# A change to a kernel

A Trainium2 kernel in Tile. Each change is traced through the code before it is run; then its result is given, and at the end why.

## The inputs

From the reference program:

~~~python
D_MODEL = 1024
BATCH = 1
SEQ = 512
DEPTH = 1
HEAD_DIM = 64
RWKV_HEADS = 4
RWKV_N = 64
RWKV_W = RWKV_HEADS * RWKV_N
RWKV_DECAY_RANK = 64
RWKV_AAA_RANK = 64
RWKV_GATE_RANK = 128
RWKV_LN_EPS = 64e-5
MLSTM_HEADS = 4
MLSTM_DV = 64
MLSTM_DK = 32
MLSTM_W = MLSTM_HEADS * MLSTM_DV
MLSTM_CONV = 4
MLSTM_CHUNK = 64
GATE_SOFTCAP = 15.0
SWA_Q_HEADS = 4
SWA_KV_HEADS = 2
SWA_WINDOW = 128
SWA_W = SWA_Q_HEADS * HEAD_DIM
SWA_KV_W = SWA_KV_HEADS * HEAD_DIM
FOX_HEADS = 4
FOX_W = FOX_HEADS * HEAD_DIM
ATTN_BLOCK = 128
REL_BUCKETS = 32
REL_MAX_DIST = 128
D_FF = 2816
FFN_CONV = 3
NORM_EPS = 1e-6
RWKV_SPLITS = (RWKV_W, RWKV_W, RWKV_W, RWKV_DECAY_RANK, RWKV_AAA_RANK, RWKV_GATE_RANK)
MLSTM_SPLITS = (2 * MLSTM_HEADS * MLSTM_DK, MLSTM_W, MLSTM_W, MLSTM_HEADS, MLSTM_HEADS)
SWA_SPLITS = (SWA_W, SWA_KV_W, SWA_KV_W)
FOX_SPLITS = (FOX_W, FOX_W, FOX_W, FOX_HEADS)
GROUP_SPLITS = (sum(RWKV_SPLITS), sum(MLSTM_SPLITS), sum(SWA_SPLITS), sum(FOX_SPLITS))
CHUNK = 64
def setup_inputs(seed=0):
    out = dict(first_inputs(seed))
    for name, value in second_inputs(seed + 1).items():
        if name != "x":
            out[name + "_2"] = value
    return out
def setup_inputs(seed=0):
    import zlib
    import numpy as np
    out = dict(_drawn_inputs(seed))
    spreads = {}
    factors = {'rwkv_w_up': 3.314,
     'rwkv_ln_b': 5.078,
     'mlstm_conv_b': 2.866,
     'mlstm_b_i': 8.0,
     'swa_sinks': 8.0,
     'ffn_conv_b': 4.006,
     'ffn1_norm_2': 8.0,
     'mix_norm_2': 3.45,
     'b_a_2': 61.751,
     'gla_out_norm_2': 64.0,
     'ffn2_norm_2': 31.92,
     'final_norm_2': 7.455}
    for name, (base, spread) in spreads.items():
        noise = np.random.default_rng([zlib.crc32(name.encode()), seed]).standard_normal(out[name].shape)
        drawn = base * np.exp(spread * noise) if base else spread * noise
        out[name] = jnp.asarray(drawn.astype(out[name].dtype))
    for name, factor in factors.items():
        out[name] = (out[name] * factor).astype(out[name].dtype)
    return out
~~~

## The kernel

This version passes the check below. Parts that the changes do not touch are left out, as marked.

~~~python
import math
from contextlib import ExitStack
import numpy as np
import concourse.bass as bass
import concourse.tile as tile
from concourse import mybir
F32 = mybir.dt.float32
F32R = mybir.dt.float32r
AF = mybir.ActivationFunctionType
ALU = mybir.AluOpType
AX = mybir.AxisListType
PSUM = bass.MemoryType.PSUM
P = 128
T = 512
DM = 1024
KD = DM // P
DFF = 2816
MF = DFF // P
EPS = 1e-6
ALL, LEFT, RIGHT = slice(0, T), slice(0, T // 2), slice(T // 2, T)
class Core:
    def __init__(self, tc, ctx, params, consts, bytes_, pcol, ccol, bcol):
        self.tc, self.nc = tc, tc.nc
        nc = tc.nc
        self.pcol, self.ccol, self.bcol = pcol, ccol, bcol
        pool = lambda name, bufs, space=None: ctx.enter_context(
            tc.tile_pool(name=name, bufs=bufs, **({"space": space} if space else {})))
        self.cp = pool("cp", 1)
        self.wst = pool("wst", 3)
        self.whi = pool("whi", 2)
        self.wlo = pool("wlo", 2)
        self.tmp = pool("tmp", 2)
        self.acc = pool("acc", 2, PSUM)
        self.par = self.cp.tile([P, params.shape[1]], F32, tag="par", name="par")
        nc.scalar.dma_start(self.par, params)
        self.con = self.cp.tile([P, consts.shape[1]], F32, tag="con", name="con")
        nc.scalar.dma_start(self.con, consts)
        self.byt = self.cp.tile([P, bytes_.shape[1]], mybir.dt.uint8, tag="byt", name="byt")
        self.x = self.cp.tile([P, KD, T], F32, tag="x", name="x")
        self.hh = self.cp.tile([P, KD, T], F32R, tag="hh", name="hh")
        self.hl = self.cp.tile([P, KD, T], F32R, tag="hl", name="hl")
    def load_bytes(self, bytes_, tp):
        n = bytes_.shape[1]
        for i, tag in enumerate("EH"):
            cols = slice(i * n // 2, (i + 1) * n // 2)
            t = tp.tile([P, n // 2], tag)
            self.nc.gpsimd.dma_start(t, bytes_[:, cols])
            self.nc.scalar.copy(self.byt[:, cols], t)
    def pc(self, name, i=0, n=1):
        o = self.pcol[name] + i
        return self.par[:, o:o + n]
    def cc(self, name):
        o, n = self.ccol[name]
        return self.con[:, o:o + n]
    def bc(self, name):
        o, n = self.bcol[name]
        return self.byt[:, o:o + n]
    def chunk_sums(self, out, x):
        self.nc.vector.tensor_tensor_scan(out, self.bc("reset"), x, 0.0, op0=ALU.mult, op1=ALU.add)
    def psum(self, name="acc"):
        return self.acc.tile([P, T], F32, tag="acc", name=name)
    def split(self, hi, lo, src, eng="act"):
        nc = self.nc
        if eng == "act":
            nc.scalar.copy(hi, src)
        else:
            nc.vector.tensor_copy(hi, src)
        nc.vector.tensor_sub(lo, src, hi.bitcast(F32))
    def stage(self, src):
        n = src.shape[1]
        st = self.wst.tile([P, 1024], F32, tag="st", name="st")[:, :n]
        self.nc.sync.dma_start(st, src)
        return st
    def load_split(self, hi, lo, src):
        self.split(hi, lo, self.stage(src).rearrange("p (a b) -> p a b", b=hi.shape[2]))
    def weights(self, src, hold=None):
        nc = self.nc
        n = src.shape[1]
        st = self.stage(src)
        if hold is None:
            hi = self.whi.tile([P, 1024], F32R, tag="hi", name="hi")[:, :n]
            lo = self.wlo.tile([P, 1024], F32R, tag="lo", name="lo")[:, :n]
            self.split(hi, lo, st)
            return lambda i: (hi[:, i * P:(i + 1) * P], lo[:, i * P:(i + 1) * P])
        for q in range(0, n, 512):
            r = slice(0, min(512, n - q))
            self.split(hold[q // 512][:, r], hold[2 + q // 512][:, r], st[:, q:min(q + 512, n)])
        c = lambda i: slice(i % 4 * P, i % 4 * P + P)
        return lambda i: (hold[i // 4][:, c(i)], hold[2 + i // 4][:, c(i)])
    def mm3(self, ps, w, act, i, start, stop):
        nc = self.nc
        (wh, wl), (ah, al) = w(i), act(i)
        nc.tensor.matmul(ps, wh, ah, start=start, stop=False)
        nc.tensor.matmul(ps, wl, ah, start=False, stop=False)
        nc.tensor.matmul(ps, wh, al, start=False, stop=stop)
    def mm(self, ps, w, act, order, start=True, stop=True):
        for n, i in enumerate(order):
            self.mm3(ps, w, act, i, start and n == 0, stop and n == len(order) - 1)
    def h_act(self, cols=slice(0, T)):
        return lambda i: (self.hh[:, i, cols], self.hl[:, i, cols])
    def rsqrt_cols(self, y, v):
        V, i32 = self.nc.vector, mybir.dt.int32
        t = self.tmp.tile([P, 16], F32, tag="rsq_t", name="rsq_t")[:, :v.shape[1]]
        V.tensor_scalar(t.bitcast(i32), v.bitcast(i32), 1, None, op0=ALU.logical_shift_right)
        V.tensor_scalar(y.bitcast(i32), t.bitcast(i32), -1.0, float(0x5F3759DF),
                        op0=ALU.mult, op1=ALU.add)
        for _ in range(3):
            V.scalar_tensor_tensor(t, y, -0.5, y, op0=ALU.mult, op1=ALU.mult)
            V.tensor_mul(t, t, v)
            V.scalar_tensor_tensor(y, t, 1.5, y, op0=ALU.add, op1=ALU.mult)
    def squares(self, a, src, first, cols=ALL, eng=None):
        nc = self.nc
        if first:
            nc.scalar.activation(a[:, cols], src, AF.Square)
            return
        s = self.tmp.tile([P, T], F32, tag="rms_sq", name="rms_sq")
        nc.scalar.activation(s[:, cols], src, AF.Square)
        (eng or nc.vector).tensor_add(a[:, cols], a[:, cols], s[:, cols])
    def rms(self, r, a, cols=ALL, psum=None):
        nc, psum = self.nc, psum or self.psum
        j0, j1 = cols.start // P, cols.stop // P
        n = j1 - j0
        pc = psum("rms_pc")
        for j in range(j0, j1):
            nc.tensor.matmul(pc[:, j - j0:j - j0 + 1], a[:, j * P:(j + 1) * P],
                             self.cc("ones")[:, 0:1], start=True, stop=True)
        v = self.tmp.tile([P, 4], F32, tag="rms_v", name="rms_v")[:, 0:n]
        nc.vector.tensor_scalar(v, pc[:, 0:n], 1.0 / DM, EPS, op0=ALU.mult, op1=ALU.add)
        rc = self.tmp.tile([P, 4], F32, tag="rms_rc", name="rms_rc")[:, 0:n]
        self.rsqrt_cols(rc, v)
        pb = psum("rms_pb")
        for j in range(n):
            nc.tensor.matmul(pb[:, j * P:(j + 1) * P], rc[:, j:j + 1].to_broadcast([P, P]),
                             self.cc("ident"), start=True, stop=True)
        if r is None:
            return pb[:, 0:n * P]
        nc.scalar.copy(r[:, cols], pb[:, 0:n * P])
    def new_r(self):
        self.r = self.tmp.tile([P, T], F32, tag="rms_r", name="rms_r", bufs=1)
        return self.r
    def new_a(self):
        return self.tmp.tile([P, T], F32, tag="rms_acc", name="rms_acc", bufs=1)
    def head_rsqrt(self, psum, sq, nh, mul, add, low=None, more=None):
        nc = self.nc
        n = len(sq)
        pick = self.cc("hsel") if nh == 2 else self.cc("ones")[:, 0:1]
        pc = psum("hr_pc")
        for j in range(4):
# ... lines 149 to 155 left out
        v = self.tmp.tile([P, 16], F32, tag="hr_v", name="hr_v")[:, :4 * n * nh]
        if low is None:
            nc.vector.tensor_scalar(v, pc[:, :4 * n * nh], mul, add, op0=ALU.mult, op1=ALU.add)
        else:
            nc.vector.tensor_scalar_max(v, pc[:, :4 * n * nh], low)
        rc = self.tmp.tile([P, 16], F32, tag="hr_rc", name="hr_rc")[:, :4 * n * nh]
        self.rsqrt_cols(rc, v)
        w = P // nh
        for i in range(n):
            pb = psum("hr_pb")
            for j in range(4):
                for a in range(nh):
                    o = (j * n + i) * nh + a
                    nc.tensor.matmul(pb[a * w:(a + 1) * w, j * P:(j + 1) * P],
                                     rc[:, o:o + 1].to_broadcast([P, w]),
                                     self.cc("ident"), start=True, stop=True)
            yield pb
    def prenorm_tile(self, gname, m, cols=ALL):
        nc = self.nc
        g = self.pc(gname, m)
        nc.scalar.activation(self.hh[:, m, cols], self.x[:, m, cols], AF.Copy, scale=g)
        nc.vector.scalar_tensor_tensor(self.hl[:, m, cols], self.x[:, m, cols], g,
                                       self.hh[:, m, cols].bitcast(F32),
                                       op0=ALU.mult, op1=ALU.subtract)
    def prenorm_half(self, gname):
        def between(cols):
            for m in range(KD):
                self.prenorm_tile(gname, m, cols)
        return between
    def prenorm(self, gname, psum=None):
        a = self.new_a()
        for m in range(KD):
            self.prenorm_tile(gname, m)
        for m in range(KD):
            self.squares(a, self.x[:, m, :], m == 0)
        self.rms(self.new_r(), a, psum=psum)
    def project(self, w_ap, idx, psum=None):
        w = self.weights(w_ap[idx])
        ps = (psum or self.psum)("proj")
        self.mm(ps, w, self.h_act(), range(KD))
        return ps
class Segment:
    def __init__(self, c, ctx, name):
        self.c = c
        pool = lambda n, **k: ctx.enter_context(c.tc.tile_pool(name=name + n, bufs=1, **k))
        self.sp = pool("s")
        self.pp = ctx.enter_context(c.tc.tile_pool(name=name + "p", bufs=6, space=PSUM))
        self.turn = 0
    def psum(self, name="ps"):
        return self.pp.tile([P, T], F32, tag="ps", name=name)
    def slot(self, tag, dtype=F32):
        return self.sp.tile([P, T], dtype, tag=tag, name=tag)
    def small(self, tag, shape):
        return self.sp.tile(shape, F32, tag=tag, name=tag)
    def scratch(self, n=T):
        self.turn = (self.turn + 1) % 8
        return self.sp.tile([P, T + 2], F32, tag=f"t{self.turn}", name="t")[:, 0:n]
    def hold(self, tags):
        return [self.slot(t, F32R) for t in tags]
    def post(self, m, ps, cols, gname):
        c = self.c
        if m == 0:
            self.yt, self.a = [None] * KD, c.new_a()
        if cols.start == 0:
            self.yt[m] = self.slot(f"{self.ytag}{m}")
        c.nc.scalar.activation(self.yt[m][:, cols], ps[:, cols], AF.Copy, scale=c.pc(gname, m))
        c.squares(self.a, ps[:, cols], m == 0, cols)
    def residual(self, cols, gnext):
        c = self.c
        V = c.nc.vector
        r = c.rms(None, self.a, cols)
        for m in range(KD):
            t, x = self.yt[m][:, cols], c.x[:, m, cols]
            V.tensor_mul(t, t, r)
            V.tensor_add(x, x, t)
            c.prenorm_tile(gnext, m, cols)
    def next_rms(self, cols=ALL):
        c = self.c
        self.a = c.new_a()
        for m in range(KD):
            c.squares(self.a, c.x[:, m, cols], m == 0, cols, c.nc.gpsimd)
        c.rms(c.new_r(), self.a, cols)
    LEAD_HOLD = [[], [], [f"h{q}" for q in range(4)]]
    def lead_weights(self, w_up, idx, holds=LEAD_HOLD):
        return [self.c.weights(w_up[i], self.hold(h) if h else None) for i, h in zip(idx, holds)]
    def lead(self, w_up, idx, ws, more):
        c = self.c
        tiles = [(w, self.psum()) for w in ws]
        for cols in (LEFT, RIGHT):
            for k in range(KD):
                for w, ps in tiles:
                    c.mm3(ps[:, cols], w, c.h_act(cols), k, k == 0, k == KD - 1)
        res = {i: ps for i, (w, ps) in zip(idx, tiles)}
        res.update((i, c.project(w_up, i, self.psum)) for i in more)
        self.next_rms()
        return res
    def out_proj(self, w_out, act, order, holds, emit, between, after, started={}):
        c = self.c
        ws = {}
# ... lines 255 to 267 left out
        for cols in (LEFT, RIGHT):
# ... lines 269 to 273 left out
    def up(self, w_up, gate, ready):
        c = self.c
        V = c.nc.vector
# ... lines 277 to 286 left out
    CHUNKS = ((0, 8), (8, 16), (16, 22))
    def f_act(self, k0, cols):
        return lambda i: (self.fh[k0 + i][:, cols], self.fl[k0 + i][:, cols])
    def down_weights(self, w_down, m, n):
        k0, k1 = self.CHUNKS[n]
        return self.c.weights(w_down[m][:, k0 * P:k1 * P])
    def down_tile(self, w_down, m, ps, cols, ws=()):
        for n, (k0, k1) in enumerate(self.CHUNKS):
            w = ws[n] if n < len(ws) else self.down_weights(w_down, m, n)
            self.c.mm(ps[:, cols], w, self.f_act(k0, cols), range(k1 - k0), n == 0, n == 2)
    def held(self, w_down, m):
        c = self.c
        res = []
        for n in range(2):
            h, l = (t[:, 4 * n:4 * n + 4, RIGHT] for t in (c.hh, c.hl))
            c.load_split(h, l, w_down[m][:, 8 * n * P:8 * (n + 1) * P])
            res.append(lambda i, n=n: tuple(
                t[:, 4 * n + i // 2, T // 2 + i % 2 * P:T // 2 + (i % 2 + 1) * P]
                for t in (c.hh, c.hl)))
        k0, k1 = self.CHUNKS[2]
        res.append(c.weights(w_down[m][:, k0 * P:k1 * P], self.hold([f"h{q}" for q in range(4)])))
        return res
    def down(self, w_down, emit, between, after=lambda: None):
# ... lines 310 to 329 left out
def conv_gate(c, sg):
    nc = c.nc
    def gate(m, ps):
        g = sg.scratch(T + 2)
        nc.gpsimd.memset(g[:, 0:2], 0.0)
        nc.vector.tensor_mul(g[:, 2:T + 2], ps, c.r)
        s = sg.scratch()
        nc.scalar.activation(s, g[:, 0:T], AF.Copy, scale=c.pc("ffn_conv_w", m))
        for j in (1, 2):
            nc.vector.scalar_tensor_tensor(s, g[:, j:T + j], c.pc("ffn_conv_w", j * MF + m), s,
                                           op0=ALU.mult, op1=ALU.add)
        nc.scalar.activation(s, s, AF.Gelu_apprx_tanh, bias=c.pc("ffn_conv_b", m))
        return s
    return gate
def silu_gate(c, sg):
    def gate(m, ps):
        g = sg.scratch()
        c.nc.vector.tensor_mul(g, ps, c.r)
        c.nc.scalar.activation(g, g, AF.Silu)
        return g
    return gate
def add_half(c):
    def emit(m, ps, cols):
        x = c.x[:, m, cols]
        c.nc.vector.scalar_tensor_tensor(x, ps[:, cols], 0.5, x, op0=ALU.mult, op1=ALU.add)
    return emit
class Rwkv:
    def __init__(self, c, ctx, w_in, up, dram):
        self.c, self.w_in, self.up, self.dram = c, w_in, up, dram
        pool = lambda name, bufs, **k: ctx.enter_context(
            c.tc.tile_pool(name=name, bufs=bufs, **k))
        self.t1, self.t2 = pool("rw1", 1), pool("rw2", 2)
        self.psm = pool("rwps", 2, space=PSUM)
        self.psc = pool("rwpc", 1, space=PSUM)
        self.st = None
    def psum(self, name="ps"):
        return self.psm.tile([P, T], F32, tag="ps", name=name)
    def cpsum(self, name):
        return self.psc.tile([P, T], F32, tag="pc", name=name)
    def full(self, tag):
        return self.t1.tile([P, T], F32, tag=tag, name=tag)
    def work(self):
        return self.t2.tile([P, T + 1], F32, tag="w", name="w", bufs=8)
    def prepare(self, load):
        c = self.c
        nc, V, A, PE = c.nc, c.nc.vector, c.nc.scalar, c.nc.tensor
        psum, full = self.psum, self.full
        one_mu = self.t1.tile([P, 8], F32, tag="one_mu", name="one_mu")
        V.tensor_scalar(one_mu, c.pc("rwkv_mu", 0, 8), -1.0, 1.0, op0=ALU.mult, op1=ALU.add)
        one_ka = self.t1.tile([P, 2], F32, tag="one_ka", name="one_ka")
        V.tensor_scalar(one_ka, c.pc("rwkv_k_a", 0, 2), -1.0, 1.0, op0=ALU.mult, op1=ALU.add)
        z = [None] * 8
        for i in (6, 2, 3, 0, 1, 4, 5, 7):
            ps = c.project(self.w_in, i, psum if i in (3, 0) else None)
            zp = self.work()
            nc.gpsimd.memset(zp[:, 0:1], 0.0)
            V.tensor_mul(zp[:, 1:T + 1], ps, c.r)
            z[i] = c.x[:, i, :]
            t = self.work()[:, 0:T]
            A.activation(t, zp[:, 1:T + 1], AF.Copy, scale=one_mu[:, i:i + 1])
            V.scalar_tensor_tensor(z[i], zp[:, 0:T], c.pc("rwkv_mu", i), t,
                                   op0=ALU.mult, op1=ALU.add)
        load()
        A.activation(z[6][0:64, :], z[6][0:64, :], AF.Tanh)
        K0 = math.exp(-0.5)
        ar, sg, aa, kk, eb, sq = [], [], [], [], [], []
        for p in range(2):
            pw = psum("pw")
            PE.matmul(pw, self.up[0:64, p * P:(p + 1) * P], z[6][0:64, :], start=True, stop=True)
            ar.append(self.t1.tile([P, 2, T], F32, tag=f"ar{p}", name=f"ar{p}"))
            sg.append(ar[p][:, 0, :])
            A.activation(sg[p], pw, AF.Sigmoid, bias=c.pc("rwkv_w0", p))
            pa = psum("pa")
            PE.matmul(pa, self.up[64:128, p * P:(p + 1) * P], z[6][64:128, :], start=True, stop=True)
            aa.append(full(f"a{p}"))
            A.activation(aa[p], pa, AF.Sigmoid, bias=c.pc("rwkv_a0", p))
            kk.append(full(f"kk{p}"))
            V.tensor_scalar_mul(kk[p], z[2 + p], c.pc("rwkv_k_k", p))
            sq.append(self.work()[:, 0:T])
            A.activation(sq[p], kk[p], AF.Square)
        A.activation(z[7], z[7], AF.Sigmoid)
        kn = list(c.head_rsqrt(psum, sq, 2, 1.0, 0.0, low=1e-24))
        self.dec = self.t1.tile([P, 2, 8], F32, tag="dec", name="dec")
        for p in range(2):
            cs = self.work()[:, 0:T]
            c.chunk_sums(cs, sg[p])
            eb.append(ar[p][:, 1, :])
            A.activation(eb[p], cs, AF.Exp, scale=-K0)
            V.tensor_copy(self.dec[:, p, :], eb[p].rearrange("p (a b) -> p a b", b=64)[:, :, 63])
            V.tensor_mul(kk[p], kk[p], kn[p])
            V.tensor_sub(sg[p], cs, sg[p])
            A.activation(sg[p], sg[p], AF.Exp, scale=-K0)
            V.scalar_tensor_tensor(sg[p], kk[p], -1.0, sg[p], op0=ALU.mult, op1=ALU.mult)
            A.activation(cs, cs, AF.Exp, scale=K0)
            V.tensor_mul(kk[p], kk[p], aa[p])
            V.tensor_mul(kk[p], kk[p], cs)
            V.tensor_scalar(aa[p], aa[p], c.pc("rwkv_k_a", p), one_ka[:, p:p + 1],
                            op0=ALU.mult, op1=ALU.add)
            V.tensor_mul(aa[p], aa[p], z[2 + p])
            V.tensor_mul(eb[p], eb[p], z[p])
            V.tensor_mul(z[p], z[p], aa[p])
            V.tensor_mul(aa[p], aa[p], cs)
            brk = self.t1.tile([P, P], F32, tag="brk", name="brk")
            V.tensor_scalar_mul(brk, c.cc("bones"), c.pc("rwkv_r_k", p))
            pb = psum("pb")
            PE.matmul(pb, brk, z[p], start=True, stop=True)
            V.tensor_mul(z[p], pb, z[4 + p])
        self.ar, self.al, self.be, self.ka, self.rh, self.z = ar, sg, kk, aa, eb, z
        self.y = [z[6], z[2]]
        self.blocks = {}
        self.invert()
        self.pm = [[self.work()[:, 0:384].rearrange("p (a b) -> p a b", a=3) for _ in range(4)]
                   for _ in range(2)]
        self.xs = [self.t1.tile([P, 256], F32, tag=f"xs{p}", name=f"xs{p}") for p in range(2)]
        for t in self.pm[0] + self.pm[1] + self.xs:
            nc.gpsimd.memset(t, 0.0)
    def invert(self):
        c = self.c
        nc, V, A, PE = c.nc, c.nc.vector, c.nc.scalar, c.nc.tensor
        self.lt = self.t1.tile([P, 4, 2, 2, P], F32, tag="lt", name="lt")
# ... lines 450 to 463 left out
        down = self.dram.tile([8, 16 * 256], F32, tag="inv1", name="inv1")
# ... lines 465 to 480 left out
        self.inv = self.dram.tile([8, 4, 4 * 512], F32, tag="inv2", name="inv2")
        nc.gpsimd.dma_start(self.inv.rearrange("b j (s e) -> (b j s) e", s=4), inv)
    def local(self, j):
        c = self.c
        nc, V, A, PE = c.nc, c.nc.vector, c.nc.scalar, c.nc.tensor
        psum = self.psum
        tj = slice(j * P, (j + 1) * P)
        tile_ = lambda shape, tag, n=2: self.t2.tile(shape, F32, tag=tag, name=tag, bufs=n)
# ... lines 489 to 563 left out
    def chain(self, j):
        c = self.c
        nc, V, A, PE = c.nc, c.nc.vector, c.nc.scalar, c.nc.tensor
        tok, pm, zw = self.blocks.pop(j)
        if self.st is None:
            self.st = self.t2.tile([P, 2, P], F32, tag="st", name="st", bufs=3)
            nc.gpsimd.memset(self.st, 0.0)
        us = [self.t2.tile([P, P], F32, tag=f"u{p}", name=f"u{p}", bufs=1) for p in range(2)]
        before = []
        for ch in range(2):
# ... lines 574 to 581 left out
            sn = self.t2.tile([P, 2, P], F32, tag="st", name="st", bufs=3)
# ... lines 583 to 587 left out
            for p in range(2):
                V.scalar_tensor_tensor(sn[:, p, :], sn[:, p, :],
                                       self.dec[:, p, 2 * j + ch:2 * j + ch + 1], c.cc("bones"),
                                       op0=ALU.mult, op1=ALU.mult)
            self.st = sn
        py = self.cpsum("py")
        for p in range(2):
            for ch in range(2):
                t0 = j * P + 64 * ch
                PE.matmul(py[:, p * P + 64 * ch:p * P + 64 * ch + 64], before[ch][:, p, :],
                          self.rh[p][:, t0:t0 + 64], start=p == 0 and ch == 0, stop=False)
            for q, src in ((0, us[p]), (2, tok[p][:, 3, :])):
                for h in range(2):
                    PE.matmul(py[64 * h:64 * h + 64, p * P:(p + 1) * P], src[:, 64 * h:64 * h + 64],
                              pm[2 * p + h][:, q, :], start=False,
                              stop=p == 1 and q == 2)
        for p in range(2):
            A.copy(self.y[p][:, j * P:(j + 1) * P], py[:, p * P:(p + 1) * P])
    def steps(self):
        for j in range(4):
            yield from self.local(j)
            yield
            if j > 0:
                self.chain(j - 1)
                yield
        self.chain(3)
        yield
        self.finish()
        yield
    def finish(self):
        c = self.c
        nc, V, A, PE = c.nc, c.nc.vector, c.nc.scalar, c.nc.tensor
        sq, y = [], self.y
        for p in range(2):
            pmn = self.psum("pmn")
            PE.matmul(pmn, c.cc("bones"), y[p], start=True, stop=True)
            V.scalar_tensor_tensor(y[p], pmn, -1.0 / 64, y[p], op0=ALU.mult, op1=ALU.add)
            sq.append(self.work()[:, 0:T])
            A.activation(sq[p], y[p], AF.Square)
        for p, rs in enumerate(c.head_rsqrt(self.psum, sq, 2, 1.0 / 64, 64e-5)):
            V.tensor_mul(y[p], y[p], rs)
            V.tensor_scalar(y[p], y[p], c.pc("rwkv_ln_w", p), c.pc("rwkv_ln_b", p),
                            op0=ALU.mult, op1=ALU.add)
            V.tensor_add(y[p], y[p], self.z[p])
            pg = self.psum("pg")
            PE.matmul(pg, c.gup[:, p * P:(p + 1) * P], self.z[7], start=True, stop=True)
            V.tensor_mul(y[p], y[p], pg)
class Mixers:
    def __init__(self, c, ctx, w_in, spare):
        self.c, self.w_in = c, w_in
        pool = lambda name, bufs, **k: ctx.enter_context(
            c.tc.tile_pool(name=name, bufs=bufs, **k))
        self.mp = pool("mx", 1)
        self.psm = pool("mxps", 3, space=PSUM)
        self.b = spare
        self.half = self.mp.tile([P, 256], mybir.dt.bfloat16, tag="half", name="half")
        for i, n in enumerate(("ident", "above")):
            c.nc.gpsimd.tensor_copy(self.half[:, i * P:(i + 1) * P], c.cc(n))
        self.yb = [self.tile([P, T], f"yb{p}") for p in range(2)]
        self.yc = [self.tile([P, T], f"yc{p}") for p in range(2)]
    def psum(self, name="ps"):
        return self.psm.tile([P, T], F32, tag="ps", name=name)
    def tile(self, shape, tag, bufs=1):
        return self.mp.tile(shape, F32, tag=tag, name=tag, bufs=bufs)
    def scratch(self):
        return self.tile([P, T + 3], "g", 2)[:, 0:T]
    def values(self, n):
        c = self.c
        ps = c.project(self.w_in, n)
        t = self.scratch()
        c.nc.vector.tensor_mul(t, ps, c.r)
        pt = self.psum("pt")
        for j in range(4):
            c.nc.tensor.transpose(pt[:, j * P:(j + 1) * P], t[:, j * P:(j + 1) * P], c.cc("ident"))
        return pt.rearrange("p (a b) -> p a b", a=4)
    def gates(self):
        c = self.c
        V, A, PE = c.nc.vector, c.nc.scalar, c.nc.tensor
        ps = c.project(self.w_in, 19)
        u, th, b = self.scratch(), self.scratch(), self.b
        V.tensor_mul(u, ps, c.r)
        V.tensor_scalar(u, u, c.pc("gate_b"), None, op0=ALU.add)
        A.activation(th, u, AF.Tanh, scale=1.0 / 15.0)
        V.tensor_scalar(th, th, c.cc("is_cap"), 15.0, op0=ALU.mult, op1=ALU.mult)
        V.scalar_tensor_tensor(u, u, c.cc("not_cap"), th, op0=ALU.mult, op1=ALU.add)
        A.activation(th, u, AF.Abs)
        A.activation(th, th, AF.Exp, scale=-1.0)
        A.activation(th, th, AF.Ln, bias=1.0)
        V.scalar_tensor_tensor(th, u, 0.0, th, op0=ALU.min, op1=ALU.subtract)
        V.tensor_tensor_scan(b, c.cc("ones")[:, 0:1].to_broadcast([P, T]), th, 0.0,
                             op0=ALU.mult, op1=ALU.add)
        R = 97
        pe = self.psum("pe")[0:R, :]
        PE.matmul(pe, c.cc("ident")[:, 2:2 + R], u, start=True, stop=True)
        pb = self.psum("pb")[0:R, :]
        PE.matmul(pb, c.cc("ident")[:, 1:1 + R], b, start=True, stop=True)
        e, self.guard, self.top = th[0:R, :], self.tile([P, T], "A"), self.tile([P, T], "B")
        guard = self.guard[0:R, :]
        A.copy(guard, pb)
        V.tensor_sub(e, pe, guard)
        V.tensor_tensor_scan(self.top[0:R, :], e, e, 0.0, op0=ALU.max, op1=ALU.max)
        V.tensor_add(guard, guard, self.top[0:R, :])
        A.activation(guard, guard, AF.Exp, scale=-1.0)
        pc = self.psum("pc")
# ... lines 692 to 694 left out
        self.e = self.tile([P, 16], "e")
        V.tensor_copy(self.e, pc[:, 0:16])
    def mlstm_inputs(self):
        c = self.c
        nc, V, A = c.nc, c.nc.vector, c.nc.scalar
        self.qk = []
        for n in range(2):
            ps = c.project(self.w_in, 8 + n)
            zp = self.tile([P, T + 3], "g", 2)
            nc.gpsimd.memset(zp[:, 0:3], 0.0)
            V.tensor_mul(zp[:, 3:T + 3], ps, c.r)
            t = self.tile([P, T], "CD"[n])
# ... lines 707 to 712 left out
        self.mv = self.tile([P, 4, 2, 192], "E")
# ... lines 714 to 718 left out
        self.den = self.tile([P, T], "F")
        nc.gpsimd.memset(self.den, 0.0)
    def mlstm_head(self, h):
        c = self.c
        V, A, PE = c.nc.vector, c.nc.scalar, c.nc.tensor
# ... lines 724 to 729 left out
        dg = self.tile([P, 4, P], "G")
        V.tensor_add(dg, four(pm), c.cc("below").unsqueeze(1).to_broadcast([P, 4, P]))
        ex = self.tile([P, 1280], "H")
# ... lines 733 to 756 left out
    def mlstm_finish(self):
        c = self.c
        V, A = c.nc.vector, c.nc.scalar
# ... lines 760 to 773 left out
    def window_bias(self, scr, rel, hot):
        nc = self.c.nc
        rl = self.tile([33, 4], "rl")
        nc.gpsimd.memset(rl, 1.0)
        nc.gpsimd.dma_start(rl[0:32, :], rel)
        ht = self.tile([P, T], "F")[0:33, 0:383]
        nc.gpsimd.dma_start(ht, hot)
        ps = self.psum()
        nc.tensor.matmul(ps[0:4, 0:383], rl, ht, start=True, stop=True)
        row = self.tile([P, T], "A")[0:4, 0:383]
# ... lines 784 to 787 left out
    def window_inputs(self, scr):
        c = self.c
        V, A = c.nc.vector, c.nc.scalar
        self.bias = self.tile([P, 4, 256], "swb")
# ... lines 792 to 795 left out
        for n, f in ((12, 0.125), (13, 0.125), (14, 1.0)):
            ps = c.project(self.w_in, n)
            self.sq.append(self.tile([P, T], f"sw{n}"))
            V.scalar_tensor_tensor(self.sq[-1], ps, f, c.r, op0=ALU.mult, op1=ALU.mult)
        self.sv = self.tile([P, T], "C").rearrange("p (a b) -> p a b", a=4)
        A.copy(self.sv, self.values(24))
    def window_block(self, j):
        c = self.c
        V, A, PE = c.nc.vector, c.nc.scalar, c.nc.tensor
        k0 = P if j == 0 else 0
        tj = slice(j * P, (j + 1) * P)
        sv = self.tile([P, 1280], "H")[:, 0:1024].rearrange("p (a b c) -> p a b c", a=2, b=2)
        for kv in range(2):
# ... lines 809 to 814 left out
            V.tensor_add(s[:, :, k0:256], ps.rearrange("p (a b) -> p a b", a=2)[:, :, k0:256],
                         self.bias[:, 2 * kv:2 * kv + 2, k0:256])
            sink = c.pc("sinks", 2 * kv, 2)
            mx, es, sm = (self.tile([P, 2], t, 2) for t in ("smx", "ses", "ssm"))
            V.tensor_reduce(mx, s[:, :, k0:256], axis=AX.X, op=ALU.max)
            V.tensor_max(mx, mx, sink)
            V.tensor_sub(es, sink, mx)
            V.tensor_scalar_mul(mx, mx, -1.0)
            for g in range(2):
                A.activation(s[:, g, k0:256], s[:, g, k0:256], AF.Exp, bias=mx[:, g:g + 1],
                             accum_out=sm[:, g:g + 1])
            A.activation(es, es, AF.Exp)
# ... lines 827 to 829 left out
            for g in range(2):
                V.tensor_scalar_mul(s[:, g, k0:256], s[:, g, k0:256], sm[:, g:g + 1])
                for b in range(k0 // P, 2):
                    PE.transpose(pt[:, g, b * P:(b + 1) * P], s[:, g, b * P:(b + 1) * P],
                                 c.cc("ident"))
            A.copy(s[:, :, k0:256], pt[:, :, k0:256])
            po = self.psum("po")
            for b in range(k0 // P, 2):
                for g in range(2):
                    PE.matmul(po[64 * g:64 * g + 64, 0:P], self.sv[:, j - 1 + b, r],
                              s[:, g, b * P:(b + 1) * P], start=b == k0 // P, stop=b == 1)
            A.copy(self.yc[kv][:, tj], po[:, 0:P])
    def fox_inputs(self, p):
        c = self.c
        nc, V, A = c.nc, c.nc.vector, c.nc.scalar
        self.fqk = []
        for w in range(2):
            ps = c.project(self.w_in, 15 + 2 * w + p)
            for g in range(2):
                row = self.b[32 * (2 * p + g):32 * (2 * p + g) + 1, :]
                t = self.tile([P, T], "ABCD"[2 * w + g])
                nc.gpsimd.memset(t[64:128, :], 0.0)
                V.scalar_tensor_tensor(t[0:64, :], ps[64 * g:64 * g + 64, :], 1.0 if w else 0.125,
                                       c.r[64 * g:64 * g + 64, :], op0=ALU.mult, op1=ALU.mult)
                if w == 0:
                    A.copy(t[64:65, :], row)
                    nc.gpsimd.memset(t[96:97, :], 1.0)
                else:
                    nc.gpsimd.memset(t[64:65, :], 1.0)
                    A.activation(t[96:97, :], row, AF.Copy, scale=-1.0)
                self.fqk.append(t)
        self.fv = self.tile([P, 1536], "E")[:, 0:T].rearrange("p (a b) -> p a b", a=4)
        A.copy(self.fv, self.values(22 + p))
    def fox_block(self, p, j, out):
        c = self.c
        V, A, PE = c.nc.vector, c.nc.scalar, c.nc.tensor
        n = (j + 1) * P
        wt = []
        for g in range(2):
            ps = self.psum("ps")
            PE.matmul(ps[:, 0:n], self.fqk[g][:, j * P:n], self.fqk[2 + g][:, 0:n],
                      start=True, stop=False)
            PE.matmul(ps[:, j * P:n], self.half[:, 0:P], self.half[:, P:2 * P], start=False, stop=True)
            mx, sm = (self.tile([P, 1], t, 4) for t in ("fmx", "fsm"))
            V.tensor_reduce(mx, ps[:, 0:n], axis=AX.X, op=ALU.max, negate=True)
            s = self.tile([P, T], "FG"[g])
            A.activation(s[:, 0:n], ps[:, 0:n], AF.Exp, bias=mx, accum_out=sm)
            V.reciprocal(sm, sm)
            V.tensor_scalar_mul(s[:, 0:n], s[:, 0:n], sm)
            pt = self.psum("pt")
            for b in range(j + 1):
                PE.transpose(pt[:, b * P:(b + 1) * P], s[:, b * P:(b + 1) * P], c.cc("ident"))
            A.copy(s[:, 0:n], pt[:, 0:n])
            wt.append(s)
        po = self.psum("po")
        for b in range(j + 1):
            for g in range(2):
                PE.matmul(po[64 * g:64 * g + 64, 0:P], self.fv[:, b, 64 * g:64 * g + 64],
                          wt[g][:, b * P:(b + 1) * P], start=b == 0, stop=b == j)
        A.copy(out[:, j * P:n], po[:, 0:P])
    def steps(self, scr, rel, hot, out):
        self.window_bias(scr, rel, hot)
        yield
        self.gates()
        yield
        self.mlstm_inputs()
        yield
        for h in range(4):
            self.mlstm_head(h)
            yield
        self.window_inputs(scr)
        yield
        self.mlstm_finish()
        yield
        for j in range(4):
            self.window_block(j)
            yield
        for p in range(2):
            self.fox_inputs(p)
            out.append(self.tile([P, T], f"sw{12 + p}"))
            yield
            for j in range(4):
                self.fox_block(p, j, out[p])
                yield
MERGE = "MMMMMMMMMMMMMRRRRRRRMMRRMMMRRRRRRMMMRRRRRMMR"
def mixer1(c, x_in, w_in, w_out, up, rel, hot, bytes_):
    nc, tc = c.nc, c.tc
    put = lambda i, t: c.split(c.hh[:, i, :], c.hl[:, i, :], t)
    with ExitStack() as ctx:
        dram = ctx.enter_context(tc.tile_pool(name="dram", bufs=1, space=bass.MemoryType.DRAM))
        scr = dram.tile([4, P * 383], F32, tag="scr", name="scr")
        rw = Rwkv(c, ctx, w_in, up, dram)
        mx = Mixers(c, ctx, w_in, c.x[:, 3, :])
        c.prenorm("norm_mix_pre", mx.psum)
        out = []
        streams = {"R": rw.steps(), "M": mx.steps(scr, rel, hot, out)}
        rw.prepare(lambda: c.load_bytes(bytes_, mx))
        for s in MERGE:
            next(streams[s], None)
        for i, t in enumerate(mx.yb + mx.yc + out):
            put(2 + i, t)
        started = {}
        for m in range(2):
            w, ps = c.weights(w_out[m]), c.psum()
            c.mm(ps, w, c.h_act(), range(2, KD), stop=False)
            started[m] = w, ps
        for p in range(2):
            put(p, rw.y[p])
        nc.gpsimd.dma_start(c.x, x_in)
    return started
def mixer2(c, sg, w_in, ready, w_out, wa2_in, after):
    nc = c.nc
    V, A, PE = nc.vector, nc.scalar, nc.tensor
    psum, slot = sg.psum, sg.slot
    four = lambda t: t.rearrange("p (a b) -> p a b", a=4)
    proj = lambda i, own=False: ready[i] if i in ready else c.project(w_in, i, psum if own else None)
    wa2 = slot("h2")[0:16, 0:256]
    nc.gpsimd.dma_start(wa2, wa2_in)
# ... lines 948 to 950 left out
    for p in range(2):
        pa = psum("pa")
        PE.matmul(pa, wa2[:, p * P:(p + 1) * P], al, start=True, stop=True)
        t = sg.scratch()
        A.activation(t, pa, AF.Abs, bias=c.pc("b_a_2", p))
        A.activation(t, t, AF.Exp, scale=-1.0)
        A.activation(t, t, AF.Ln, bias=1.0)
        m = sg.scratch()
        V.tensor_scalar(m, pa, c.pc("b_a_2", p), 0.0, op0=ALU.add, op1=ALU.min)
        V.tensor_sub(t, m, t)
        b.append(slot(f"fh{8 + p}"))
        c.chunk_sums(b[p], t)
    qk = []
    for n in range(4):
        qk.append(slot(f"fh{10 + n}"))
        V.scalar_tensor_tensor(qk[n], proj(n, True), 0.125 if n < 2 else 1.0, c.r,
                               op0=ALU.mult, op1=ALU.mult)
    q, k = qk[:2], qk[2:]
# ... lines 969 to 1011 left out
                    V.tensor_mul(dst, four(ps), c.cc("ident").unsqueeze(1).to_broadcast([P, 4, P]))
# ... lines 1013 to 1026 left out
        A.activation(e, e, AF.Exp, scale=1.0 / 16)
        V.tensor_mul(k[p], k[p], e)
        e = sg.scratch()
        A.activation(e, b[p], AF.Exp, scale=1.0 / 16)
# ... lines 1031 to 1075 left out
        ps = proj(21 + m)
# ... lines 1077 to 1085 left out
        ps = proj(17 + m)
# ... lines 1087 to 1095 left out
    def emit(m, ps, cols):
        V.tensor_add(c.x[:, m, cols], c.x[:, m, cols], ps[:, cols])
# ... lines 1098 to 1105 left out
    def emit(cols):
        for m in range(KD):
            c.squares(a, c.x[:, m, cols], m == 0, cols)
        c.rms(r, a, cols)
        for m in range(KD):
            t = sg.scratch()[:, cols]
            nc.vector.scalar_tensor_tensor(t, c.x[:, m, cols], c.pc("final_norm_2", m), r[:, cols],
                                           op0=ALU.mult, op1=ALU.mult)
            nc.sync.dma_start(out[:, m, cols], t)
    return emit
def pack_w(w):
    k, m = w.shape
    return np.ascontiguousarray(
        w.reshape(k // P, P, m // P, P).transpose(2, 1, 0, 3).reshape(m // P, P, k))
def build_consts():
    def table():
        cols, parts = {}, []
        def add(name, a):
            b = np.zeros((P, a.shape[1]), a.dtype)
            b[:a.shape[0]] = a
            cols[name] = (sum(q.shape[1] for q in parts), a.shape[1])
            parts.append(b)
        return cols, parts, add
# ... lines 1129 to 1132 left out
    fcol, fparts, add = table()
    add("ident", f32(np.eye(P)))
    add("ones", f32(np.ones((P, P))))
    add("bones", f32(blk(64)))
    add("above", f32(np.where(lower.T, -1e30, 0.0)))
    add("below", f32(np.where(lower, 1e30, 0.0)))
    add("hsel", f32((i[:, None] // 64) == np.arange(2)[None, :]))
# ... lines 1140 to 1145 left out
    bcol, bparts, add = table()
# ... lines 1147 to 1157 left out
    bucket = np.where(dc < 16, dc, np.minimum(big, 31))
    hot = np.zeros((33, 383), np.float32)
    hot[bucket[ok], np.arange(383)[ok]] = 1.0
    hot[32, ~ok] = -1e30
    return (fcol, np.concatenate(fparts, 1)), (bcol, np.concatenate(bparts, 1)), hot
def pack_params(vecs):
    cols, parts, o = {}, [], 0
    for name, v in vecs:
        v = np.asarray(v).reshape(-1)
        n = -(-v.size // P)
        b = np.zeros((n * P,), np.float32)
        b[:v.size] = v
        cols[name] = o
        parts.append(b.reshape(n, P).T)
        o += n
    return cols, np.ascontiguousarray(np.concatenate(parts, 1))
def build_program(tc, x_in, w_in, w_out, w_up, w_down, f1_up, f1_down, w_in2, w_out2, f2_up, f2_down,
                  wa_up, g_up, wa2, rel, params, consts, bytes_, hot, out, cols):
    nc = tc.nc
    with ExitStack() as ctx:
        c = Core(tc, ctx, params, consts, bytes_, *cols)
        small = {}
        for name, src in (("wa_up", wa_up), ("g_up", g_up)):
            small[name] = c.cp.tile([src.shape[0], 256], F32, tag=name, name=name)
            nc.gpsimd.dma_start(small[name], src)
        c.gup = small["g_up"]
        for m in range(KD):
            nc.sync.dma_start(c.x[:, m, :], x_in[:, m, :])
        started = mixer1(c, x_in, w_in, w_out, small["wa_up"], rel, hot, bytes_)
        sg = Segment(c, ctx, "d")
        first = [0, MF, 1]
        slots = lambda *a: [[f"f{t}{i + q}" for q in range(4)] for t, i in a]
        sg.ytag = "fh"
        ws = sg.out_proj(w_out, c.h_act, [2, 3, 4, 5, 6, 7, 0, 1], slots(("l", 0), ("l", 4), ("l", 8)),
                         lambda m, ps, cols: sg.post(m, ps, cols, "norm_mix_post"),
                         lambda cols: sg.residual(cols, "norm_ffn_pre"),
                         lambda: sg.lead_weights(w_up, first, slots(("h", 8), ("h", 12), ("h", 16))),
                         started)
        sg.up(w_up, conv_gate(c, sg), sg.lead(w_up, first, ws, [MF + 1]))
        sg.ytag = "t"
        ws = sg.down(w_down, lambda m, ps, cols: sg.post(m, ps, cols, "norm_ffn_post"),
                     lambda cols: sg.residual(cols, "ffn1_norm_2"),
                     lambda: sg.lead_weights(f1_up, first))
        sg.up(f1_up, silu_gate(c, sg), sg.lead(f1_up, first, ws, [MF + 1]))
        ws = sg.down(f1_down, add_half(c), c.prenorm_half("mix_norm_2"),
                     lambda: sg.lead_weights(w_in2, [4, 0, 1]))
        ws = mixer2(c, sg, w_in2, sg.lead(w_in2, [4, 0, 1], ws, [2, 3]), w_out2, wa2,
                    lambda: sg.lead_weights(f2_up, first, slots(("h", 12), ("h", 16), ("l", 18))))
        sg.up(f2_up, silu_gate(c, sg), sg.lead(f2_up, first, ws, [MF + 1]))
        sg.down(f2_down, add_half(c), final_norm(c, sg, out))
def columns1():
    m, w, f = 1024, 1800, 2312
    span = lambda a, n: list(range(a, a + n))
    cols = span(0, 1024) + span(m, 256) + span(m + 512, 256)
    for h in (0, 2, 1, 3):
        cols += span(w + 64 * h, 64)
    cols += span(w + 256, 128) + span(f, 512)
    gates = [-1] * P
    for h in range(4):
        gates[32 * h:32 * h + 3] = [f + 768 + h, m + 772 + h, m + 768 + h]
    return cols + gates + span(m + 256, 256) + span(f + 512, 256) + span(w + 384, 128)
def columns2():
    span = lambda a, n: list(range(a, a + n))
    return span(0, 512) + span(1536, 16) + [-1] * 112 + span(512, 1024) + span(1552, 1536)
def take_cols(w, cols):
    r = np.zeros((w.shape[0], len(cols)), w.dtype)
    c = np.array(cols)
    r[:, c >= 0] = w[:, c[c >= 0]]
    return r
# ... lines 1227 to 1238 left out
    (ccol, consts), (bcol, bytes_), hot = build_consts()
# ... lines 1240 to 1251 left out
def kernel(**inputs):
    import concourse.bacc as bacc
    from concourse import bass_utils
    arrays, cols = pack({n: np.asarray(v) for n, v in inputs.items()})
    nc = bacc.Bacc("TRN2", target_bir_lowering=False, num_devices=1)
    feed = {f"in_{i}_dram": v for i, v in enumerate(arrays)}
    args = [nc.dram_tensor(n, v.shape, mybir.dt.from_np(v.dtype), kind="ExternalInput").ap()
            for n, v in feed.items()]
    out = nc.dram_tensor("out_0_dram", (P, KD, T), F32, kind="ExternalOutput").ap()
# ... lines 1261 to 1266 left out
~~~

## The check

Each version is built for the chip and then run in the instruction-level simulator with its race detector on. The run must end, and the outputs must be finite and agree with the reference within bounds. A version can fail by a data race, a semaphore race, a deadlock, NaN or inf, wrong values, a read of memory that it has not written, or a refusal by the build. The simulator fills memory that was never written with NaN and refuses most reads of bytes that still belong to an earlier tile. Tile gives a tile its slot at its first write; tiles of one tag take their slots in the order in which the code first writes them, while other ready work may be reordered; a deadlock over slots is found when the kernel is built.

## Change 1, to the kernel above

~~~diff
--- before.py
+++ after.py
@@ -34,7 +34,6 @@
         self.par = self.cp.tile([P, params.shape[1]], F32, tag="par", name="par")
         nc.scalar.dma_start(self.par, params)
         self.con = self.cp.tile([P, consts.shape[1]], F32, tag="con", name="con")
-        nc.scalar.dma_start(self.con, consts)
         self.byt = self.cp.tile([P, bytes_.shape[1]], mybir.dt.uint8, tag="byt", name="byt")
         self.x = self.cp.tile([P, KD, T], F32, tag="x", name="x")
         self.hh = self.cp.tile([P, KD, T], F32R, tag="hh", name="hh")
@@ -44,7 +43,7 @@
         for i, tag in enumerate("EH"):
             cols = slice(i * n // 2, (i + 1) * n // 2)
             t = tp.tile([P, n // 2], tag)
-            self.nc.gpsimd.dma_start(t, bytes_[:, cols])
+            self.nc.sync.dma_start(t, bytes_[:, cols])
             self.nc.scalar.copy(self.byt[:, cols], t)
     def pc(self, name, i=0, n=1):
         o = self.pcol[name] + i
@@ -182,12 +181,10 @@
             for m in range(KD):
                 self.prenorm_tile(gname, m, cols)
         return between
-    def prenorm(self, gname, psum=None):
+    def all_squares(self, psum=None):
         a = self.new_a()
         for m in range(KD):
-            self.prenorm_tile(gname, m)
-        for m in range(KD):
-            self.squares(a, self.x[:, m, :], m == 0)
+            self.squares(a, self.x[:, m, :], m == 0, eng=self.nc.gpsimd)
         self.rms(self.new_r(), a, psum=psum)
     def project(self, w_ap, idx, psum=None):
         w = self.weights(w_ap[idx])
@@ -354,8 +351,8 @@
         c.nc.vector.scalar_tensor_tensor(x, ps[:, cols], 0.5, x, op0=ALU.mult, op1=ALU.add)
     return emit
 class Rwkv:
-    def __init__(self, c, ctx, w_in, up, dram):
-        self.c, self.w_in, self.up, self.dram = c, w_in, up, dram
+    def __init__(self, c, ctx, w_in, dram):
+        self.c, self.w_in, self.dram = c, w_in, dram
         pool = lambda name, bufs, **k: ctx.enter_context(
             c.tc.tile_pool(name=name, bufs=bufs, **k))
         self.t1, self.t2 = pool("rw1", 1), pool("rw2", 2)
@@ -370,7 +367,8 @@
         return self.t1.tile([P, T], F32, tag=tag, name=tag)
     def work(self):
         return self.t2.tile([P, T + 1], F32, tag="w", name="w", bufs=8)
-    def prepare(self, load):
+    FIRST = (6, 2)
+    def prepare(self, ready, wa_up, g_up, load):
         c = self.c
         nc, V, A, PE = c.nc, c.nc.vector, c.nc.scalar, c.nc.tensor
         psum, full = self.psum, self.full
@@ -380,7 +378,7 @@
         V.tensor_scalar(one_ka, c.pc("rwkv_k_a", 0, 2), -1.0, 1.0, op0=ALU.mult, op1=ALU.add)
         z = [None] * 8
         for i in (6, 2, 3, 0, 1, 4, 5, 7):
-            ps = c.project(self.w_in, i, psum if i in (3, 0) else None)
+            ps = ready[i] if i in ready else c.project(self.w_in, i, psum if i in (3, 0) else None)
             zp = self.work()
             nc.gpsimd.memset(zp[:, 0:1], 0.0)
             V.tensor_mul(zp[:, 1:T + 1], ps, c.r)
@@ -390,6 +388,10 @@
             V.scalar_tensor_tensor(z[i], zp[:, 0:T], c.pc("rwkv_mu", i), t,
                                    op0=ALU.mult, op1=ALU.add)
         load()
+        self.up = self.t1.tile([P, 256], F32, tag="up", name="up")
+        nc.sync.dma_start(self.up, wa_up)
+        self.gup = self.t1.tile([P, 256], F32, tag="gup", name="gup")
+        nc.sync.dma_start(self.gup, g_up)
         A.activation(z[6][0:64, :], z[6][0:64, :], AF.Tanh)
         K0 = math.exp(-0.5)
         ar, sg, aa, kk, eb, sq = [], [], [], [], [], []
@@ -404,7 +406,7 @@
             aa.append(full(f"a{p}"))
             A.activation(aa[p], pa, AF.Sigmoid, bias=c.pc("rwkv_a0", p))
             kk.append(full(f"kk{p}"))
-            V.tensor_scalar_mul(kk[p], z[2 + p], c.pc("rwkv_k_k", p))
+            A.activation(kk[p], z[2 + p], AF.Copy, scale=c.pc("rwkv_k_k", p))
             sq.append(self.work()[:, 0:T])
             A.activation(sq[p], kk[p], AF.Square)
         A.activation(z[7], z[7], AF.Sigmoid)
@@ -423,14 +425,14 @@
             A.activation(cs, cs, AF.Exp, scale=K0)
             V.tensor_mul(kk[p], kk[p], aa[p])
             V.tensor_mul(kk[p], kk[p], cs)
-            V.tensor_scalar(aa[p], aa[p], c.pc("rwkv_k_a", p), one_ka[:, p:p + 1],
-                            op0=ALU.mult, op1=ALU.add)
+            A.activation(aa[p], aa[p], AF.Identity, scale=c.pc("rwkv_k_a", p),
+                         bias=one_ka[:, p:p + 1])
             V.tensor_mul(aa[p], aa[p], z[2 + p])
             V.tensor_mul(eb[p], eb[p], z[p])
-            V.tensor_mul(z[p], z[p], aa[p])
+            nc.gpsimd.tensor_mul(z[p], z[p], aa[p])
             V.tensor_mul(aa[p], aa[p], cs)
             brk = self.t1.tile([P, P], F32, tag="brk", name="brk")
-            V.tensor_scalar_mul(brk, c.cc("bones"), c.pc("rwkv_r_k", p))
+            A.activation(brk, c.cc("bones"), AF.Copy, scale=c.pc("rwkv_r_k", p))
             pb = psum("pb")
             PE.matmul(pb, brk, z[p], start=True, stop=True)
             V.tensor_mul(z[p], pb, z[4 + p])
@@ -630,7 +632,7 @@
                             op0=ALU.mult, op1=ALU.add)
             V.tensor_add(y[p], y[p], self.z[p])
             pg = self.psum("pg")
-            PE.matmul(pg, c.gup[:, p * P:(p + 1) * P], self.z[7], start=True, stop=True)
+            PE.matmul(pg, self.gup[:, p * P:(p + 1) * P], self.z[7], start=True, stop=True)
             V.tensor_mul(y[p], y[p], pg)
 class Mixers:
     def __init__(self, c, ctx, w_in, spare):
@@ -640,9 +642,6 @@
         self.mp = pool("mx", 1)
         self.psm = pool("mxps", 3, space=PSUM)
         self.b = spare
-        self.half = self.mp.tile([P, 256], mybir.dt.bfloat16, tag="half", name="half")
-        for i, n in enumerate(("ident", "above")):
-            c.nc.gpsimd.tensor_copy(self.half[:, i * P:(i + 1) * P], c.cc(n))
         self.yb = [self.tile([P, T], f"yb{p}") for p in range(2)]
         self.yc = [self.tile([P, T], f"yc{p}") for p in range(2)]
     def psum(self, name="ps"):
@@ -842,6 +841,10 @@
     def fox_inputs(self, p):
         c = self.c
         nc, V, A = c.nc, c.nc.vector, c.nc.scalar
+        if p == 0:
+            self.half = self.mp.tile([P, 256], mybir.dt.bfloat16, tag="half", name="half")
+            for i, n in enumerate(("ident", "above")):
+                A.copy(self.half[:, i * P:(i + 1) * P], c.cc(n))
         self.fqk = []
         for w in range(2):
             ps = c.project(self.w_in, 15 + 2 * w + p)
@@ -912,18 +915,29 @@
                 self.fox_block(p, j, out[p])
                 yield
 MERGE = "MMMMMMMMMMMMMRRRRRRRMMRRMMMRRRRRRMMMRRRRRMMR"
-def mixer1(c, x_in, w_in, w_out, up, rel, hot, bytes_):
+def mixer1(c, x_in, w_in, w_out, wa_up, g_up, consts, rel, hot, bytes_):
     nc, tc = c.nc, c.tc
     put = lambda i, t: c.split(c.hh[:, i, :], c.hl[:, i, :], t)
     with ExitStack() as ctx:
         dram = ctx.enter_context(tc.tile_pool(name="dram", bufs=1, space=bass.MemoryType.DRAM))
         scr = dram.tile([4, P * 383], F32, tag="scr", name="scr")
-        rw = Rwkv(c, ctx, w_in, up, dram)
+        rw = Rwkv(c, ctx, w_in, dram)
         mx = Mixers(c, ctx, w_in, c.x[:, 3, :])
-        c.prenorm("norm_mix_pre", mx.psum)
         out = []
         streams = {"R": rw.steps(), "M": mx.steps(scr, rel, hot, out)}
-        rw.prepare(lambda: c.load_bytes(bytes_, mx))
+        ws = []
+        for m in range(KD):
+            if m in (1, 4):
+                ws.append(c.weights(w_in[Rwkv.FIRST[len(ws)]]))
+            nc.sync.dma_start(c.x[:, m, :], x_in[:, m, :])
+        nc.scalar.dma_start(c.con, consts)
+        ps = [c.psum() for _ in ws]
+        for m in range(KD):
+            c.prenorm_tile("norm_mix_pre", m)
+            for i, w in enumerate(ws):
+                c.mm3(ps[i], w, c.h_act(), m, m == 0, m == KD - 1)
+        c.all_squares(mx.psum)
+        rw.prepare(dict(zip(Rwkv.FIRST, ps)), wa_up, g_up, lambda: c.load_bytes(bytes_, mx))
         for s in MERGE:
             next(streams[s], None)
         for i, t in enumerate(mx.yb + mx.yc + out):
@@ -1176,14 +1190,7 @@
     nc = tc.nc
     with ExitStack() as ctx:
         c = Core(tc, ctx, params, consts, bytes_, *cols)
-        small = {}
-        for name, src in (("wa_up", wa_up), ("g_up", g_up)):
-            small[name] = c.cp.tile([src.shape[0], 256], F32, tag=name, name=name)
-            nc.gpsimd.dma_start(small[name], src)
-        c.gup = small["g_up"]
-        for m in range(KD):
-            nc.sync.dma_start(c.x[:, m, :], x_in[:, m, :])
-        started = mixer1(c, x_in, w_in, w_out, small["wa_up"], rel, hot, bytes_)
+        started = mixer1(c, x_in, w_in, w_out, wa_up, g_up, consts, rel, hot, bytes_)
         sg = Segment(c, ctx, "d")
         first = [0, MF, 1]
         slots = lambda *a: [[f"f{t}{i + q}" for q in range(4)] for t, i in a]
~~~

### Trace

1. The hunks in order.
- `Core.__init__` loses `nc.scalar.dma_start(self.con, consts)`; the tile `con` stays, unwritten there.
- `load_bytes` issues its two loads from `nc.sync` in place of `nc.gpsimd`; tags E and H of pool mx.
- `prenorm` becomes `all_squares`: no tile preparation, and the adds go to GpSimd; tags rms_acc, rms_sq, rms_r.
- `Rwkv.__init__` drops `up`; `prepare` takes `ready, wa_up, g_up, load`, with `FIRST = (6, 2)`.
- `prepare` loads tiles `up` and `gup` ([P, 256], pool rw1).
- Three VectorE operations go to ScalarE (kk, aa, brk), and one to GpSimd (`z[p]` times `aa[p]`).
- `finish` reads `self.gup`.
- `half` moves from `Mixers.__init__` to `fox_inputs(0)`, with ScalarE copies.
- `mixer1` loads x, two weights and consts, and runs projections 6 and 2 interleaved with `prenorm_tile`.
- `build_program` drops the small tiles and the x loads.

2. `con`: who reads it before the new write? The tile is now filled by `nc.scalar.dma_start(c.con, consts)` in `mixer1`. Before that line run the constructors and the loop over m. `Rwkv.__init__` makes only pools. `Mixers.__init__` no longer calls `c.cc(n)`. `c.weights` and `stage` use no constant. The first reader is `rms` in `c.all_squares(mx.psum)`, `self.cc("ones")[:, 0:1]`, written after the load in the code. `prenorm_tile` reads only `c.pc`, hence `par`, whose load remains in the constructor. Tile's tracking makes the read wait on the load. Closed.

3. Weights loop by hand. At m=0 only `x[:, 0, :]` is loaded. At m=1, `len(ws)` is 0, so `w_in[6]` is staged, then x 1. At m=4, `len(ws)` is 1, so `w_in[2]` is staged. At m=7 only x is loaded. Thus ws has two entries in the order of `FIRST`. Pools: wst has 3 slots and uses 2; whi and wlo have 2 slots each and use both. The next `c.project` (i=3) needs a third hi tile and waits for the matmuls of w_in[6], which do not depend on it. No cycle arises.

4. PSUM. `ps = [c.psum() for _ in ws]` takes both slots of `acc`. Pool totals are acc 2, rwps 2, rwpc 1, mxps 3: eight banks, unchanged. The two groups interleave: at m=0 each opens with start true in its own bank; at m=7 each ends with stop on the third matmul of `mm3`. The Trainium skill's PSUM page says a `first_mm` clears bits of one bank times the written quadrants, so groups in separate banks do not disturb each other. Middle trip m=3: start and stop both false, six matmuls, three into each. Each bank gets 24 products in all, as `mm` would give.

5. Do the held acc slots block? They are released by `V.tensor_mul(zp[:, 1:T + 1], ps, c.r)`, which needs `c.r`. `c.r` comes from `rms` through `mx.psum`, three other banks, and `tmp`. Its matmuls come after the 48 interleaved ones on TensorE, and need only a, `con` and rc. Projections 3 and 0 use `rwps`; projection 1 is the next on acc, after both ready tiles have been read. No circular wait.

6. Is hh ready per trip? `prenorm_tile("norm_mix_pre", m)` writes `hh[:, m, :]` and `hl[:, m, :]`, and `mm3` with i=m reads exactly those. Later projections read all eight, all written. z[i] overwrites `c.x[:, i, :]`: its earlier readers are prenorm and the squares, both earlier in the code, and the write waits additionally on `c.r`, which depends on all eight squares. `mx.b` is x row 3, first used in `gates`, after `prepare`; unchanged.

7. `all_squares`: m=0 writes a directly; m=1 to 7 square into rms_sq (two slots) and `nc.gpsimd.tensor_add` adds in SBUF. No PSUM operand reaches GpSimd. The sum of eight squares is the same. GpSimd after GpSimd touches the same partitions per core, and Tile adds the waits in any case.

8. `load_bytes` on sync: is a cast involved? `mx.tile` makes F32 tiles, and the Trainium skill's DMA page ties a casting DMA to GpSimd. If `bytes_` were uint8 in DRAM, the sync load would be refused. Its dtype is fixed in left-out lines (1129–1132, 1147–1157, pack); `np.zeros((P, a.shape[1]), a.dtype)` carries whatever is added. The printed lines stage `t` as F32 and then convert by `nc.scalar.copy(self.byt[:, cols], t)`. A uint8 source could go into `byt` directly with no staging, so the two-step form, cut into halves to fit E and H, points to an F32 source. On that reading no cast occurs. This stays open in part.

9. Slots E and H: these loads are the first writes of those tags, so the sync queue does not wait for an earlier tile there. The later `mlstm_inputs` E tile waits for the ScalarE copy, which waits only on the load.

10. `up` and `gup`: `dma_start(self.up, wa_up)` fills [P, 256]. Rows `64:128` of `up` were already used, so the source has 128 rows (64 + 64 ranks); the gate rank is 128 too. Both loads precede the first matmuls that use them. Tags `up` and `gup` differ from the printed rw1 tags. Space: 2 KiB move from cp to rw1, so the mixer's sum does not grow and the later segment has more.

11. ScalarE forms. `A.activation(kk[p], z[2 + p], AF.Copy, scale=...)` matches the form in `prenorm_tile`. `AF.Identity` with scale and bias as per-partition pointers computes func(scale·in + bias) by the skill's ScalarE page: aa·k_a + (1 − k_a), equal to the old pair. brk is bones times r_k, one slot; the second write waits for the first matmul. `nc.gpsimd.tensor_mul(z[p], z[p], aa[p])` has SBUF operands only, and the next `V.tensor_mul(aa[p], aa[p], cs)` is ordered after its read by Tile.

12. `half`: written at p=0, and `fox_block` reads it only after `fox_inputs(0)` in `steps`. At p=1 `self.half` persists; one slot, one tile. The bf16 values 1, 0 and −1e30 are the same conversion on another engine.

13. Names. `mixer1` takes ten arguments and the call passes ten in that order. `c.prenorm` and `c.gup` have no remaining printed user; `c.psum` and `c.h_act` exist. `dict(zip(Rwkv.FIRST, ps))` maps 6 and 2 to the right banks.

14. Weighing. No printed line gives an unordered access, a missing write or a slot cycle. The riskiest new access is the late `con` load, closed by `c.all_squares` coming after it. The remaining exposure is the source dtype of `bytes_` on the sync queue, which would be a build refusal; the staging code argues against it. The forecast is a pass.

Verdict before the run: it passes the check (chance of passing: 83 in 100).

### Result

The version passed the check.

## Why change 1 passed

A near version read memory that it had not written, or went out of bounds:

~~~text
RuntimeError: Attempt to read data for sbuf tensor con_75 (id: 7) accessed memory that's uninitialized
~~~

From that version to this one:

~~~diff
--- before.py
+++ after.py
@@ -643,7 +643,4 @@
         self.psm = pool("mxps", 3, space=PSUM)
         self.b = spare
-        self.half = self.mp.tile([P, 256], mybir.dt.bfloat16, tag="half", name="half")
-        for i, n in enumerate(("ident", "above")):
-            c.nc.gpsimd.tensor_copy(self.half[:, i * P:(i + 1) * P], c.cc(n))
         self.yb = [self.tile([P, T], f"yb{p}") for p in range(2)]
         self.yc = [self.tile([P, T], f"yc{p}") for p in range(2)]
@@ -845,4 +842,8 @@
         c = self.c
         nc, V, A = c.nc, c.nc.vector, c.nc.scalar
+        if p == 0:
+            self.half = self.mp.tile([P, 256], mybir.dt.bfloat16, tag="half", name="half")
+            for i, n in enumerate(("ident", "above")):
+                A.copy(self.half[:, i * P:(i + 1) * P], c.cc(n))
         self.fqk = []
         for w in range(2):
~~~

The riskiest place is the moved load of `con`. `Core.__init__` now only makes the tile, and `nc.scalar.dma_start(c.con, consts)` stands in `mixer1` after the x loop. Every read of `con` must therefore come later in the code, because Tile orders a read behind a write only if the write was written before it.

In this version that holds. The lines written before the load (the pools, `c.weights`, the x loads) never call `c.cc`. Of the two tables `par` and `con`, `prenorm_tile` reads only `par`, and the first reader of `con` is `self.cc("ones")[:, 0:1]` in `rms`, reached through `c.all_squares(mx.psum)`. `half` is filled in `fox_inputs` under `if p == 0:`, long after the load and before any `fox_block` reads it.

The near version filled `half` in `Mixers.__init__`, which runs at `mx = Mixers(c, ctx, w_in, c.x[:, 3, :])`, before the load. The message names `con_75` as uninitialized. It does not name the instruction, which is likely the first `c.nc.gpsimd.tensor_copy` from `c.cc("ident")`. In the kernel before the change the same copies were safe because `Core.__init__` had already issued `nc.scalar.dma_start(self.con, consts)`. The deciding rule, write before read in code order, comes from the code and the message together.

On a chip. No chip run of this version is shown, and a pass in the simulator leaves that open.

The trace in hindsight. The forecast was right. Step 2 decided it: it listed what is written before the `con` load, noted that `Mixers.__init__` no longer reads constants, and found the first reader in `rms`; step 12 closed the moved `half`. Step 8 rested on left-out lines and a guess from the staging code about the dtype of `bytes_`. The result settles that doubt for the build: the loads on `nc.sync` were accepted. The trace named no second fault.

To carry over. When a load of a constant tile is moved later in a Tile kernel, list every read of that tile in code order, constructors included, and check that each is written after the load's new place.
